# A change to a kernel

A Trainium2 kernel in Tile. Each change is traced through the code before it is run; then its result is given, and at the end why.

## The inputs

From the reference program:

~~~python
D_MODEL = 1024
BATCH = 1
SEQ = 512
DEPTH = 4
N_MIXERS = 3
D_FF = 4 * D_MODEL
Q_BLOCK = 128
ROPE_BASE = 10000.0
EPS = 1e-6
NEG_INF = -1e30
MLA_HEADS = 8
MLA_Q_RANK = 256
MLA_KV_RANK = 128
MLA_NOPE = 128
MLA_ROPE = 64
MLA_V = 128
SB_HEADS = 16
SB_HEAD_DIM = D_MODEL // SB_HEADS
RET_HEADS = 4
RET_KEY_DIM = D_MODEL // RET_HEADS
RET_VAL_DIM = 2 * D_MODEL // RET_HEADS
RET_CHUNK = 128
N_MLA_LAYERS = (DEPTH + 2) // 3
N_SB_LAYERS = (DEPTH + 1) // 3
N_RET_LAYERS = DEPTH // 3
kernel_name = "hybrid_mla_stickbreak_retention_trunk"
_drawn_inputs = setup_inputs
def setup_inputs(seed: int = 0) -> dict:
    key = jax.random.key(seed)
    ks = jax.random.split(key, 24)
    def dense(k, shape, fan_in, gain=1.0):
        return jax.random.normal(k, shape, jnp.float32) * (gain * fan_in ** -0.5)
    def gains(k, shape):
        return 1.0 + 0.05 * jax.random.normal(k, shape, jnp.float32)
    hk = RET_HEADS * RET_KEY_DIM
    hv = RET_HEADS * RET_VAL_DIM
    return {
        "x": jax.random.normal(ks[0], (BATCH, SEQ, D_MODEL), jnp.float32),
        "c": jax.random.normal(ks[1], (BATCH, D_MODEL), jnp.float32),
        "positions": jnp.broadcast_to(jnp.arange(SEQ, dtype=jnp.int32), (BATCH, SEQ)),
        "ada_w": dense(ks[2], (DEPTH, D_MODEL, 6 * D_MODEL), D_MODEL, 0.5),
        "ada_b": 0.01 * jax.random.normal(ks[3], (DEPTH, 6 * D_MODEL), jnp.float32),
        "norm_g": gains(ks[4], (DEPTH, 4, D_MODEL)),
        "ffn_w1": dense(ks[5], (DEPTH, D_MODEL, D_FF), D_MODEL),
        "ffn_w2": dense(ks[6], (DEPTH, D_FF, D_MODEL), D_FF),
        "mla_w_in": dense(ks[7], (N_MLA_LAYERS, D_MODEL, MLA_Q_RANK + MLA_KV_RANK + MLA_ROPE), D_MODEL),
        "mla_q_norm": gains(ks[8], (N_MLA_LAYERS, MLA_Q_RANK)),
        "mla_kv_norm": gains(ks[9], (N_MLA_LAYERS, MLA_KV_RANK)),
        "mla_w_q_up": dense(ks[10], (N_MLA_LAYERS, MLA_Q_RANK, MLA_HEADS * (MLA_NOPE + MLA_ROPE)), MLA_Q_RANK),
        "mla_w_kv_up": dense(ks[11], (N_MLA_LAYERS, MLA_KV_RANK, MLA_HEADS * (MLA_NOPE + MLA_V)), MLA_KV_RANK),
        "mla_w_out": dense(ks[12], (N_MLA_LAYERS, MLA_HEADS * MLA_V, D_MODEL), MLA_HEADS * MLA_V),
        "sb_w_in": dense(ks[13], (N_SB_LAYERS, D_MODEL, 3 * SB_HEADS * SB_HEAD_DIM), D_MODEL),
        "sb_w_out": dense(ks[14], (N_SB_LAYERS, SB_HEADS * SB_HEAD_DIM, D_MODEL), SB_HEADS * SB_HEAD_DIM),
        "ret_w_in": dense(ks[15], (N_RET_LAYERS, D_MODEL, 2 * hk + 2 * hv), D_MODEL),
        "ret_gn_g": gains(ks[16], (N_RET_LAYERS, hv)),
        "ret_w_out": dense(ks[17], (N_RET_LAYERS, hv, D_MODEL), hv),
    }
def setup_inputs(seed=0):
    import zlib
    import numpy as np
    out = dict(_drawn_inputs(seed))
    spreads = {}
    factors = {'mla_q_norm': 7.699, 'ret_gn_g': 4.521}
    for name, (base, spread) in spreads.items():
        noise = np.random.default_rng([zlib.crc32(name.encode()), seed]).standard_normal(out[name].shape)
        drawn = base * np.exp(spread * noise) if base else spread * noise
        out[name] = __import__('jax').numpy.asarray(drawn.astype(out[name].dtype))
    for name, factor in factors.items():
        out[name] = (out[name] * factor).astype(out[name].dtype)
    return out
~~~

## The kernel

This version passes the check below.

~~~python
from contextlib import ExitStack
import concourse.bass as bass
import concourse.tile as tile
from concourse import mybir
from concourse.masks import make_identity
from concourse._compat import with_exitstack
F32 = mybir.dt.float32
F32R = mybir.dt.float32r
I32 = mybir.dt.int32
AF = mybir.ActivationFunctionType
ALU = mybir.AluOpType
P = 128
S = 512
D = 1024
TB = S // P
KB = D // P
DFF = 4 * D
EPS = 1e-6
NEG = -1e30
MIXERS = ("mla", "sb", "ret", "mla")
MLA_SCALE = float(192.0 ** -0.5)
SB_SCALE = 0.125
NU = 52
INV_2PI = 0.15915494309189535
MAGIC = 12582912.0
TWO_PI = (6.28125, 0.0019350051879882812, 3.019916050561733e-07)
PI_LO = 3.1415925
class Trunk:
    def __init__(self, ctx, tc, ins, out, mixers):
        self.tc, self.nc = tc, tc.nc
        self.out, self.mixers = out, mixers
        self.__dict__.update({"d_" + k: v for k, v in ins.items()})
        pool = lambda name, bufs, **kw: ctx.enter_context(tc.tile_pool(name=name, bufs=bufs, **kw))
        self.cp = pool("const", 1)
        self.upool = pool("u", NU)
        self.rawp = pool("raw", 4)
        self.whp = pool("wh", 5)
        self.wlp = pool("wl", 5)
        self.rowp = pool("rows", 1)
        self.gp = pool("gains", 1)
        self.dp = pool("spill", 1, space=bass.MemoryType.DRAM)
        self.adap = pool("ada", 2)
        self.stp = pool("st", 12)
        self.ropep = pool("rope", 1)
        self.psp = {"acc": pool("ps4", 4, space=bass.MemoryType.PSUM)}
        self.psp["mmp"] = pool("psm", 2, space=bass.MemoryType.PSUM)
        self.psp["trp"] = pool("pst", 2, space=bass.MemoryType.PSUM)
    def u(self, dtype=F32, name="u"):
        return self.upool.tile([P, 512], dtype, tag="u", name=name)
    def st(self, n, name="st"):
        return self.stp.tile([P, 8], F32, tag="st", name=name)[:, 0:n]
    def bank(self, name):
        return self.psp[name].tile([P, 512], F32, tag="ps", name=name)
    def acc(self):
        return self.bank("acc")
    def mmp(self):
        return self.bank("mmp")
    def trp(self):
        return self.bank("trp")
    def split(self, hi, lo, src):
        self.nc.scalar.copy(hi, src)
        self.nc.vector.tensor_sub(lo, src, hi.bitcast(F32))
    def mm3(self, ps, l, r, start, stop):
        mm = self.nc.tensor.matmul
        first = mm(ps, l[0], r[0], start=start, stop=False)
        mm(ps, l[0], r[1], start=False, stop=False)
        mm(ps, l[1], r[0], start=False, stop=stop)
        return first
    def load_w(self, src, shape, gain=None):
        a, b = shape
        raw = self.rawp.tile([P, 1024], F32, tag="raw", name="raw")
        rv = raw[:, 0:a * b].rearrange("p (a b) -> p a b", a=a)
        self.nc.sync.dma_start(out=rv, in_=src)
        hi = self.whp.tile([P, 1024], F32R, tag="wh", name="wh")
        lo = self.wlp.tile([P, 1024], F32R, tag="wl", name="wl")
        hv = hi[:, 0:a * b].rearrange("p (a b) -> p a b", a=a)
        lv = lo[:, 0:a * b].rearrange("p (a b) -> p a b", a=a)
        if gain is None:
            self.split(hi[:, 0:a * b], lo[:, 0:a * b], raw[:, 0:a * b])
        else:
            for i in range(a):
                self.nc.scalar.activation(hv[:, i], rv[:, i], AF.Copy, scale=gain[:, i:i + 1])
                self.nc.vector.scalar_tensor_tensor(
                    lv[:, i], rv[:, i], gain[:, i:i + 1], hv[:, i].bitcast(F32), ALU.mult, ALU.subtract)
        return hv, lv
    def rstd(self, ss, n_inv=1.0, ss2=None):
        w = ss.shape[-1]
        v, r = self.st(w, "var"), self.st(w, "rstd")
        if ss2 is not None:
            self.nc.gpsimd.tensor_scalar(v, ss, ss2, EPS, ALU.add, ALU.add)
        else:
            self.nc.gpsimd.tensor_scalar(v, ss, n_inv, EPS, ALU.mult, ALU.add)
        self.nc.gpsimd.tensor_tensor(r, v, self.mhalf[:, 0:w], ALU.pow)
        return r
    def sumsq(self, src, acc_out, scale=1.0):
        junk = self.junkp.tile([P, 512], F32, tag="junk", name="junk")
        self.nc.scalar.activation(junk[:, 0:src.shape[-1]], src, AF.Square, scale=scale, accum_out=acc_out)
    def setup(self, ctx):
        nc, cp = self.nc, self.cp
        self.junkp = ctx.enter_context(self.tc.tile_pool(name="junk", bufs=1))
        cT = cp.tile([P, KB], F32, name="cT")
        nc.sync.dma_start(out=cT, in_=self.d_c.rearrange("o (kb p) -> p (o kb)", p=P))
        pos_i = cp.tile([P, TB], I32, name="pos_i")
        nc.sync.dma_start(out=pos_i, in_=self.d_positions.rearrange("o (tb p) -> p (o tb)", p=P))
        self.freq = cp.tile([P, 4], F32, name="freq")
        nc.sync.dma_start(out=self.freq, in_=self.d_freq)
        self.ident = cp.tile([P, P], F32, name="ident")
        make_identity(nc, self.ident)
        self.onesf = cp.tile([P, P], F32, name="onesf")
        nc.vector.memset(self.onesf, 1.0)
        self.ones = cp.tile([P, P], F32R, name="ones")
        nc.vector.tensor_copy(self.ones, self.onesf)
        self.mhalf = cp.tile([P, 8], F32, name="mhalf")
        nc.vector.memset(self.mhalf, -0.5)
        csg = cp.tile([P, KB], F32, name="csg")
        nc.scalar.activation(csg, cT, AF.Sigmoid)
        self.cond = cp.tile([P, KB], F32, name="cond")
        nc.vector.tensor_mul(self.cond, cT, csg)
        self.binit, self.nbias = [], 0
        for i in range(2):
            b = cp.tile([P, 512], F32, name=f"binit{i}")
            nc.gpsimd.memset(b, 0.0)
            self.binit.append(b)
        self.posc = cp.tile([P, TB], F32, name="posc")
        nc.vector.tensor_copy(self.posc, pos_i)
        self.mask = cp.tile([P, 512], F32, name="mask")
        nc.gpsimd.memset(self.mask, 0.0)
        nc.gpsimd.affine_select(out=self.mask[:, 384:512], in_=self.mask[:, 384:512], pattern=[[-1, P]],
                                compare_op=ALU.is_ge, fill=NEG, base=0, channel_multiplier=1)
        self.smask = cp.tile([P, P], F32, name="smask")
        nc.gpsimd.memset(self.smask, 0.0)
        nc.gpsimd.affine_select(out=self.smask, in_=self.smask, pattern=[[-1, P]],
                                compare_op=ALU.is_ge, fill=NEG, base=-1, channel_multiplier=1)
    def load_x(self):
        xv = self.d_x.rearrange("o (tb p) d -> p (o tb) d", p=P)
        self.xd = None
        self.x = [[self.u(name="x") for _ in (0, 1)] for _ in range(TB)]
        for tb in range(TB):
            for k in (0, 1):
                self.nc.sync.dma_start(out=self.x[tb][k], in_=xv[:, tb, k * 512:k * 512 + 512])
    def spill_x(self):
        if self.xd is None:
            self.xd = []
            return
        self.xd = [[self.dp.tile([P, 512], F32, tag=f"x{tb}{k}", name=f"x{tb}{k}") for k in (0, 1)]
                   for tb in range(TB)]
        for tb in range(TB):
            for k in (0, 1):
                self.nc.sync.dma_start(out=self.xd[tb][k], in_=self.x[tb][k])
        self.x = None
    def reload_x(self, after):
        self.x = [[self.u(name="x") for _ in (0, 1)] for _ in range(TB)]
        xv = self.d_x.rearrange("o (tb p) d -> p (o tb) d", p=P)
        for tb in range(TB):
            for k in (0, 1):
                src = self.xd[tb][k] if self.xd else xv[:, tb, k * 512:k * 512 + 512]
                self.after(self.nc.sync.dma_start(out=self.x[tb][k], in_=src), after)
    def after(self, ins, first):
        self.tc.add_manual_dep(ins.ins, first.ins.name, mybir.DependencyInfo(
            mybir.DependencyClass.NoSync, mybir.DependencyReason.SCHED_ONLY), reason="room on chip")
    def ada_group(self, l, col, finish, n_pe=0):
        nc = self.nc
        b = self.binit[self.nbias % 2]
        self.nbias += 1
        nc.sync.dma_start(out=b[0:1, :], in_=self.d_ada_b[l:l + 1, col:col + 512])
        w = self.d_ada_w[l].rearrange("(kb p) n -> p kb n", p=P)
        a = self.adap.tile([P, 512], F32, tag="acc", name="adaacc")
        ps = self.trp() if n_pe else None
        n_dve = KB - n_pe
        for c in range(4):
            raw = self.rawp.tile([P, 1024], F32, tag="raw", name="adaraw")
            rv = raw.rearrange("p (a b) -> p a b", a=2)
            nc.sync.dma_start(out=rv, in_=w[:, 2 * c:2 * c + 2, col:col + 512])
            for i in range(2):
                kb = 2 * c + i
                if kb < n_dve:
                    nc.vector.scalar_tensor_tensor(
                        a, rv[:, i], self.cond[:, kb:kb + 1], b if kb == 0 else a, ALU.mult, ALU.add)
                else:
                    cb = self.condb[:, kb * P - 512:kb * P - 384]
                    nc.tensor.matmul(ps, cb, rv[:, i], start=kb == n_dve, stop=False)
            if c < 3:
                yield
        hi = self.adap.tile([P, 512], F32R, tag="ahi", name="ahi", bufs=1)
        lo = self.adap.tile([P, 512], F32R, tag="alo", name="alo", bufs=1)
        self.split(hi, lo, a)
        ps = ps or self.trp()
        nc.tensor.matmul(ps, self.ones, hi, start=n_pe == 0, stop=False)
        nc.tensor.matmul(ps, self.ones, lo, start=False, stop=True)
        finish(ps)
    ROWS = {"S": 1, "sh": 0, "G": 2}
    def row_finish(self, name, l, part, half, ps, dst, parts):
        nc = self.nc
        if name == "sh":
            nc.scalar.copy(dst, ps[0:parts])
            return
        i = 2 * part + (name == "G")
        g = self.gp.tile([P, 512], F32, tag="g", name="grow")[0:parts]
        src = self.d_norm_g[l, i:i + 1, half * 512:half * 512 + 512]
        nc.sync.dma_start(out=g, in_=src.broadcast_to([parts, 512]))
        if name == "S":
            nc.vector.scalar_tensor_tensor(dst, ps[0:parts], 1.0, g, ALU.add, ALU.mult)
        else:
            nc.vector.tensor_mul(dst, ps[0:parts], g)
    def new_row(self, name):
        return self.rowp.tile([P, D], F32, tag=name, name="row" + name)
    def ada_direct(self, l, part, names, rows, n_pe):
        for name in names:
            rows[name] = self.new_row(name)
            for half in (0, 1):
                cols = slice(half * 512, half * 512 + 512)
                for _ in self.ada_group(l, (3 * part + self.ROWS[name]) * D + half * 512, lambda ps: self.row_finish(
                        name, l, part, half, ps, rows[name][:, cols], P), n_pe):
                    pass
    def ada_steps(self, l, parts, n_pe=0):
        parked = {p: {n: self.dp.tile([1, D], F32, tag=f"row{l}{p}{n}", name=f"row{l}{p}{n}") for n in self.ROWS}
                  for p in parts}
        def go():
            for p in parts:
                for name in ("S", "sh", "G"):
                    for half in (0, 1):
                        cols = slice(half * 512, half * 512 + 512)
                        t = self.gp.tile([P, 512], F32, tag="ro", name="rowout")[0:1]
                        yield from self.ada_group(l, (3 * p + self.ROWS[name]) * D + half * 512,
                                                  lambda ps: self.row_finish(name, l, p, half, ps, t, 1), n_pe)
                        self.nc.sync.dma_start(out=parked[p][name][:, cols], in_=t)
                        yield
        return parked, go()
    def load_rows(self, parked, names, rows):
        for n in names:
            rows[n] = self.new_row(n)
            self.nc.sync.dma_start(out=rows[n], in_=parked[n].broadcast_to([P, D]))
    def new_h(self):
        self.h = [(self.u(F32R, "hh"), self.u(F32R, "hl")) for _ in range(KB)]
    def pre_norm_tb(self, rows, tb):
        nc = self.nc
        if tb == 0:
            self.new_h()
        xs = self.x[tb]
        ss = self.st(2, "ssx")
        xg = []
        for k in (0, 1):
            self.sumsq(xs[k], ss[:, k:k + 1], scale=1.0 / 32.0)
            t = self.u(name="xg")
            nc.vector.tensor_mul(t, xs[k], rows["S"][:, k * 512:k * 512 + 512])
            xg.append(t)
        r = self.rstd(ss[:, 0:1], ss2=ss[:, 1:2])
        for k in (0, 1):
            nc.vector.scalar_tensor_tensor(
                xg[k], xg[k], r, rows["sh"][:, k * 512:k * 512 + 512], ALU.mult, ALU.add)
            ps = self.trp()
            for j in range(4):
                nc.tensor.transpose(ps[:, j * P:j * P + P], xg[k][:, j * P:j * P + P], self.ident)
            for j in range(4):
                hh, hl = self.h[4 * k + j]
                self.split(hh[:, tb * P:tb * P + P], hl[:, tb * P:tb * P + P], ps[:, j * P:j * P + P])
    def y_half(self, G, tb, half, ps, ypart, st):
        nc = self.nc
        g = G[:, half * 512:half * 512 + 512]
        if ypart is None:
            self.sumsq(ps, st[:, half:half + 1], scale=1.0 / 32.0)
            yg = self.u(name="yg")
            nc.vector.tensor_mul(yg, ps, g)
        else:
            yg = ypart
            nc.vector.tensor_add(yg, ps, yg)
            self.sumsq(yg, st[:, half:half + 1], scale=1.0 / 32.0)
            nc.vector.tensor_mul(yg, yg, g)
        return yg
    def post_norm_tb(self, tb, ygs, st):
        r = self.rstd(st[:, 0:1], ss2=st[:, 1:2])
        for k in (0, 1):
            x = self.x[tb][k]
            self.nc.vector.scalar_tensor_tensor(x, ygs[k], r, x, ALU.mult, ALU.add)
    def out_proj(self, G, lhs, wsrc, nkb, ypart, tail, gain=None, reload=False):
        before, each = tail
        before()
        ygs = [[None, None] for _ in range(TB)]
        sts = [self.st(2, "ssy") for _ in range(TB)]
        for half in (0, 1):
            accs = [self.acc() for _ in range(TB)]
            tail_kb = 8 if half == 1 else 0
            for kb in range(0, nkb - tail_kb, 2):
                w = self.load_w(wsrc(kb, half), (2, 512), None if gain is None else gain[:, kb:kb + 2])
                for i in (0, 1):
                    l = lhs(kb + i)
                    for tb in range(TB):
                        sl = slice(tb * P, tb * P + P)
                        first = self.mm3(accs[tb], (l[0][:, sl], l[1][:, sl]), (w[0][:, i], w[1][:, i]),
                                         kb + i == 0, kb + i == nkb - 1)
                        if reload and kb == nkb - 6 and tb == 0:
                            reload = self.reload_x(first)
            if half == 0:
                for tb in range(TB):
                    ygs[tb][0] = self.y_half(G, tb, 0, accs[tb], ypart and ypart[tb][0], sts[tb])
            else:
                ws = [self.load_w(wsrc(kb, half), (2, 512), None if gain is None else gain[:, kb:kb + 2]) for kb in range(nkb - tail_kb, nkb, 2)]
                for tb in range(TB):
                    sl = slice(tb * P, tb * P + P)
                    for kb in range(nkb - tail_kb, nkb):
                        w = ws[(kb - nkb + tail_kb) // 2]
                        i = kb % 2
                        l = lhs(kb)
                        self.mm3(accs[tb], (l[0][:, sl], l[1][:, sl]), (w[0][:, i], w[1][:, i]),
                                 kb == 0, kb == nkb - 1)
                    ygs[tb][1] = self.y_half(G, tb, 1, accs[tb], ypart and ypart[tb][1], sts[tb])
                    self.post_norm_tb(tb, ygs[tb], sts[tb])
                    each(tb)
    def ffn(self, l, rows, tail, bg, tables):
        nc = self.nc
        w1 = self.d_ffn_w1[l].rearrange("(kb p) f -> p kb f", p=P)
        w2 = self.d_ffn_w2[l].rearrange("(fb p) n -> p fb n", p=P)
        h = self.h
        ypart = None
        for q in range(4):
            h1 = []
            def ffn1(fb, w, parts):
                if len(h1) <= fb:
                    h1.append((self.u(F32R, "h1h"), self.u(F32R, "h1l")))
                hh, hl = h1[fb]
                for sl in parts:
                    n = sl.stop - sl.start
                    ps = self.mmp()[:, 0:n]
                    for kb in range(KB):
                        self.mm3(ps, (w[0][:, kb], w[1][:, kb]), (h[kb][0][:, sl], h[kb][1][:, sl]),
                                 kb == 0, kb == KB - 1)
                    r = self.u(name="relu")[:, 0:n]
                    nc.scalar.activation(r, ps, AF.Relu)
                    nc.vector.tensor_mul(r, ps, r)
                    self.split(hh[:, sl], hl[:, sl], r)
            def wq(fb):
                f0 = (8 * q + fb) * P
                w = self.load_w(w1[:, :, f0:f0 + P], (KB, P))
                next(bg, None)
                return w
            fb = 0
            if q == 0:
                ws = [wq(i) for i in range(4)]
                for sl in (slice(0, 256), slice(256, 512)):
                    for i in range(4):
                        ffn1(i, ws[i], [sl])
                fb = 4
            while fb < 8:
                ffn1(fb, wq(fb), [slice(0, 512)])
                fb += 1
                if q == 1 and fb == 4:
                    tables()
            src = lambda kb, half: w2[:, 8 * q + kb:8 * q + kb + 2, half * 512:half * 512 + 512]
            if q < 3:
                if q == 0:
                    ypart = [[None, None] for _ in range(TB)]
                for half in (0, 1):
                    accs = [self.acc() for _ in range(TB)]
                    for kb in range(0, 8, 2):
                        w = self.load_w(src(kb, half), (2, 512))
                        next(bg, None)
                        for i in (0, 1):
                            for tb in range(TB):
                                sl = slice(tb * P, tb * P + P)
                                self.mm3(accs[tb], (h1[kb + i][0][:, sl], h1[kb + i][1][:, sl]),
                                         (w[0][:, i], w[1][:, i]), kb + i == 0, kb + i == 7)
                    for tb in range(TB):
                        if q == 0:
                            ypart[tb][half] = self.u(name="y")
                            nc.scalar.copy(ypart[tb][half], accs[tb])
                        else:
                            nc.vector.tensor_add(ypart[tb][half], accs[tb], ypart[tb][half])
            else:
                self.out_proj(rows["G"], lambda kb: h1[kb], src, 8, ypart, tail)
    def sincos(self, a, n, sin_out, cos_out):
        nc = self.nc
        g = nc.vector
        k, t = (self.u(name="ropet")[:, 0:n] for _ in range(2))
        for unit in (4096.0, 1.0):
            g.tensor_scalar(k, a, INV_2PI / unit, MAGIC, ALU.mult, ALU.add)
            g.tensor_scalar(k, k, -MAGIC, None, ALU.add)
            for c in TWO_PI:
                g.tensor_scalar(t, k, -c * unit, None, ALU.mult)
                nc.vector.tensor_add(a, a, t)
        g.tensor_scalar(a, a, PI_LO, -PI_LO, ALU.min, ALU.max)
        nc.scalar.activation(sin_out, a, AF.Sin)
        nc.scalar.activation(t, a, AF.Sin, scale=0.5)
        nc.vector.tensor_mul(t, t, t)
        g.tensor_scalar(cos_out, t, -2.0, 1.0, ALU.mult, ALU.add)
    def rope_T(self, col):
        nc = self.nc
        pi = self.u(I32, "posi")
        nc.sync.dma_start(out=pi, in_=self.d_positions.broadcast_to([P, S]))
        a = self.u(name="angle")
        nc.vector.tensor_copy(a, pi)
        nc.vector.tensor_scalar(a, a, self.freq[:, col:col + 1], None, ALU.mult)
        self.sn = self.ropep.tile([P, S], F32, tag="sinT", name="sinT")
        self.cs = self.ropep.tile([P, S], F32, tag="cosT", name="cosT")
        self.sincos(a, S, self.sn, self.cs)
    def ret_tables(self):
        self.rope_T(1)
    def mla_tables(self):
        nc = self.nc
        self.rope_T(0)
        nc.vector.tensor_scalar(self.sn, self.sn, self.freq[:, 2:3], None, ALU.mult)
        frow = self.ropep.tile([P, 32], F32, tag="frow", name="frow")
        nc.sync.dma_start(out=frow, in_=self.d_freq_row.broadcast_to([P, 32]))
        self.snk = self.ropep.tile([P, TB, 64], F32, tag="snk", name="snk")
        self.csk = self.ropep.tile([P, TB, 64], F32, tag="csk", name="csk")
        a, sk, ck = (self.u(name="ropek")[:, 0:128] for _ in range(3))
        for tb in range(TB):
            nc.vector.tensor_scalar(a[:, tb * 32:tb * 32 + 32], frow, self.posc[:, tb:tb + 1], None, ALU.mult)
        self.sincos(a, 128, sk, ck)
        skv, ckv = (t.rearrange("p (t c) -> p t c", t=TB) for t in (sk, ck))
        for o, sign in ((0, -1.0), (32, 1.0)):
            nc.vector.tensor_scalar(self.snk[:, :, o:o + 32], skv, sign, None, ALU.mult)
            nc.vector.tensor_scalar(self.csk[:, :, o:o + 32], ckv, 1.0, None, ALU.mult)
    def mla(self, j, rows, tail, bg, begin):
        nc = self.nc
        h = self.h
        w_in = self.d_mla_w_in[j].rearrange("(kb p) n -> p kb n", p=P)
        wi = [self.load_w(w_in[:, 2 * c:2 * c + 2, :], (2, 448)) for c in range(4)]
        gq = self.ropep.tile([P, 2], F32, tag="gq", name="gq")
        nc.sync.dma_start(out=gq, in_=self.d_mla_q_norm[j].rearrange("(kb p) -> p kb", p=P))
        gkv = self.ropep.tile([P, 1], F32, tag="gkv", name="gkv")
        nc.sync.dma_start(out=gkv, in_=self.d_mla_kv_norm[j].rearrange("(p o) -> p o", o=1))
        sn, cs = self.sn, self.cs
        begin()
        lat = [self.u(name="lat") for _ in range(TB)]
        for tb in range(TB):
            sl = slice(tb * P, tb * P + P)
            ps = self.acc()
            for kb in range(KB):
                w = wi[kb // 2]
                i = kb % 2
                self.mm3(ps[:, 0:448], (h[kb][0][:, sl], h[kb][1][:, sl]), (w[0][:, i], w[1][:, i]),
                         kb == 0, kb == KB - 1)
            sq, skv_ = self.st(1, "ssq"), self.st(1, "sskv")
            self.sumsq(ps[:, 0:256], sq, 1.0 / 16.0)
            self.sumsq(ps[:, 256:384], skv_)
            rq, rkv = self.rstd(sq), self.rstd(skv_, 1.0 / 128.0)
            l = lat[tb]
            nc.vector.tensor_scalar(l[:, 0:256], ps[:, 0:256], rq, None, ALU.mult)
            nc.vector.tensor_scalar(l[:, 256:384], ps[:, 256:384], rkv, None, ALU.mult)
            t = self.junkp.tile([P, 64], F32, tag="kpe", name="kpe")
            kp = ps[:, 384:448]
            swap = kp.rearrange("p (a c) -> p a c", a=2)[:, ::-1, :]
            nc.vector.tensor_mul(t.rearrange("p (a c) -> p a c", a=2), swap,
                                 self.snk[:, tb].rearrange("p (a c) -> p a c", a=2))
            nc.vector.tensor_mul(l[:, 384:448], kp, self.csk[:, tb])
            nc.vector.tensor_add(l[:, 448:512], l[:, 384:448], t)
            nc.vector.tensor_add(l[:, 384:448], l[:, 384:448], t)
        latT = [None] * 4
        for b in (2, 0, 1, 3):
            ps = self.trp()
            for tb in range(TB):
                nc.tensor.transpose(ps[:, tb * P:tb * P + P], lat[tb][:, b * P:b * P + P], self.ident)
            latT[b] = (self.u(F32R, "lath"), self.u(F32R, "latl"))
            self.split(latT[b][0], latT[b][1], ps)
        qT, kvT, kpT = latT[0:2], latT[2], latT[3]
        wq = self.d_mla_w_q_up[j].rearrange("(kb p) n -> p kb n", p=P)
        wkv = self.d_mla_w_kv_up[j].rearrange("p (o n) -> p o n", o=1)
        H = [{} for _ in range(8)]
        grp, pair = {}, {}
        def A(hd):
            s, e = H[hd], hd % 2
            if hd % 4 == 0:
                wk = self.load_w(wkv[:, :, hd * 256:hd * 256 + 1024], (1, 1024), gain=gkv)
                grp["wk"] = [w[:, 0].rearrange("p (h t c) -> p h t c", h=4, t=2) for w in wk]
                grp["V"] = []
            wk = grp["wk"]
            psk = self.mmp()
            self.mm3(psk, (wk[0][:, hd % 4, 0], wk[1][:, hd % 4, 0]), kvT, True, True)
            s["k"] = (self.u(F32R, "knh"), self.u(F32R, "knl"))
            self.split(s["k"][0], s["k"][1], psk)
            if e == 0:
                pair["w"], pe, sw = self.load_wq(wq[:, :, hd * 192:hd * 192 + 384], gq)
                ps1, ps2 = self.mmp(), self.mmp()
                for ps, x in ((ps1, pe), (ps2, sw)):
                    for kb in (0, 1):
                        self.mm3(ps, (x[0][:, kb], x[1][:, kb]), qT[kb], kb == 0, kb == 1)
                t1, t2 = self.u(name="qpe1"), self.u(name="qpe2")
                nc.vector.tensor_mul(t1, ps1, cs)
                nc.vector.tensor_mul(t2, ps2, sn)
                nc.vector.tensor_add(t1, t1, t2)
                for i in (0, 1):
                    t = self.u(F32R, "qpe")
                    own, other = (slice(0, 64), slice(64, 128)) if i == 0 else (slice(64, 128), slice(0, 64))
                    nc.scalar.copy(t[own], t1[own])
                    nc.vector.tensor_sub(t[other], t1[own], t[own].bitcast(F32))
                    H[hd + i]["qp"] = t
            wv = pair["w"]
            psq = self.mmp()
            for kb in (0, 1):
                self.mm3(psq, (wv[0][:, kb, e], wv[1][:, kb, e]), qT[kb], kb == 0, kb == 1)
            s["q"] = (self.u(F32R, "qnh"), self.u(F32R, "qnl"))
            self.split(s["q"][0], s["q"][1], psq)
            if hd % 4 == 0:
                for tb in range(TB):
                    sl = slice(tb * P, tb * P + P)
                    ps = self.mmp()
                    self.mm3(ps, (kvT[0][:, sl], kvT[1][:, sl]), (wk[0][:, :, 1], wk[1][:, :, 1]), True, True)
                    v = (self.u(F32R, "vh"), self.u(F32R, "vl"))
                    self.split(v[0], v[1], ps)
                    grp["V"].append(v)
            s["V"] = [tuple(x[:, hd % 4 * P:hd % 4 * P + P] for x in v) for v in grp["V"]]
        def B(hd):
            s = H[hd]
            s["rows"], s["z"] = self.softmax_rows(s["q"], s["k"], s["qp"], kpT)
        def B2(hd):
            s = H[hd]
            r = self.st(4, "rz")
            nc.vector.reciprocal(r, s["z"])
            for qb, e in enumerate(s["rows"]):
                nc.vector.tensor_scalar(e, e, r[:, qb:qb + 1], None, ALU.mult)
        def C1(hd):
            H[hd]["pT"] = self.to_T(H[hd]["rows"])
        def C2(hd):
            s = H[hd]
            ps = self.mmp()
            self.av(ps, s["V"], s["pT"])
            s["o"] = self.u(name="oT")
            nc.scalar.copy(s["o"], ps)
        self.pipeline(8, A, B, B2, C1, C2, bg)
        wo = self.d_mla_w_out[j].rearrange("(kb p) n -> p kb n", p=P)
        self.proj_out_T([s["o"] for s in H], wo, rows, tail)
    def pipeline(self, n, A, B, B2, C1, C2, bg):
        A(0)
        for t in range(n + 2):
            if 1 <= t <= n:
                B2(t - 1)
            if t < n:
                B(t)
            if t + 1 < n:
                A(t + 1)
            if t >= 2:
                C2(t - 2)
            if 1 <= t <= n:
                C1(t - 1)
            for _ in range(3):
                next(bg, None)
        for _ in bg:
            pass
    def load_wq(self, src, gain):
        nc = self.nc
        raw = self.rawp.tile([P, 1024], F32, tag="raw", name="raw")
        rv = raw[:, 0:768].rearrange("p (k h c) -> p k h c", k=2, h=2)
        nc.sync.dma_start(out=raw[:, 0:768].rearrange("p (k c) -> p k c", k=2), in_=src)
        parts = [self.whp.tile([P, 1024], F32R, tag="wh", name="wh"),
                 self.wlp.tile([P, 1024], F32R, tag="wl", name="wl")]
        views = [t.rearrange("p (k c) -> p k c", k=2) for t in parts]
        for k in (0, 1):
            g = gain[:, k:k + 1]
            for c0, c1, o0, o1 in ((0, P, 0, 256), (P, 192, 256, 384)):
                hi, lo = (v[:, k, o0:o1].rearrange("p (h c) -> p h c", h=2) for v in views)
                nc.scalar.activation(hi, rv[:, k, :, c0:c1], AF.Copy, scale=g)
                nc.vector.scalar_tensor_tensor(lo, rv[:, k, :, c0:c1], g, hi.bitcast(F32), ALU.mult, ALU.subtract)
            for v in views:
                a = v[:, k, 256:384].rearrange("p (h t c) -> p h t c", h=2, t=2)
                b = v[:, k, 384:512].rearrange("p (h t c) -> p h t c", h=2, t=2)
                for t in (0, 1):
                    nc.gpsimd.tensor_scalar(b[:, :, t], a[:, :, 1 - t].bitcast(F32), 1.0, None, ALU.mult)
        return ([v[:, :, 0:256].rearrange("p k (h c) -> p k h c", h=2) for v in views],
                [v[:, :, 256:384] for v in views], [v[:, :, 384:512] for v in views])
    def proj_out_T(self, oT, wo, rows, tail, gain=None):
        parts = {}
        def lhs(kb):
            if kb not in parts:
                parts[kb] = (self.u(F32R, "oh"), self.u(F32R, "ol"))
                self.split(parts[kb][0], parts[kb][1], oT[kb])
            return parts[kb]
        self.out_proj(rows["G"], lhs, lambda kb, half: wo[:, kb:kb + 2, half * 512:half * 512 + 512],
                      len(oT), None, tail, gain, reload=True)
    def softmax_rows(self, qn, kn, qp, kpT):
        nc = self.nc
        mm = nc.tensor.matmul
        rows = []
        m, z = self.st(4, "max"), self.st(4, "sum")
        for qb in range(TB):
            n = (qb + 1) * P
            sl = slice(qb * P, qb * P + P)
            ps = self.acc()[:, 0:n]
            self.mm3(ps, (qn[0][:, sl], qn[1][:, sl]), (kn[0][:, 0:n], kn[1][:, 0:n]), True, False)
            mm(ps, qp[:, sl], kpT[0][:, 0:n], start=False, stop=False)
            mm(ps, qp[:, sl], kpT[1][:, 0:n], start=False, stop=True)
            if qb == 0:
                t = self.u(name="probs")
                e = t[:, 0:P]
            elif qb == 1:
                e = t[:, P:3 * P]
            else:
                e = self.u(name="probs")[:, 0:n]
            nc.vector.tensor_tensor_reduce(e, ps, self.mask[:, 384 - qb * P:512], 1.0, NEG, ALU.add, ALU.max,
                                           m[:, qb:qb + 1])
            rows.append(e)
        nc.gpsimd.tensor_scalar(m, m, -MLA_SCALE, None, ALU.mult)
        for qb, e in enumerate(rows):
            nc.scalar.activation(e, e, AF.Exp, bias=m[:, qb:qb + 1], scale=MLA_SCALE, accum_out=z[:, qb:qb + 1])
        return rows, z
    def to_T(self, rows):
        nc = self.nc
        out = []
        for g in (0, 1):
            banks = []
            for kbs in ([0, 1],) if g == 0 else ([0, 1], [2, 3]):
                ps = self.trp()
                off, spans = 0, []
                for kb in kbs:
                    start = off
                    for qb in (2 * g, 2 * g + 1):
                        if qb >= kb:
                            nc.tensor.transpose(ps[:, off:off + P], rows[qb][:, kb * P:kb * P + P], self.ident)
                            off += P
                    spans.append((start, off))
                hi, lo = self.u(F32R, "pTh"), self.u(F32R, "pTl")
                self.split(hi[:, 0:off], lo[:, 0:off], ps[:, 0:off])
                for a, b in spans:
                    banks.append((hi[:, a:b], lo[:, a:b], 256 * (g + 1) - (b - a)))
            out.append(banks)
        return out
    def av(self, ps, V, pT):
        mm = self.nc.tensor.matmul
        for banks in pT:
            calls = []
            for kb, (hi, lo, q0) in enumerate(banks):
                n = hi.shape[-1]
                o = ps[:, q0:q0 + n]
                calls.append([(o, V[kb][0], hi), (o, V[kb][0], lo), (o, V[kb][1], hi)])
            full = [c for cs_ in calls if cs_[0][2].shape[-1] == 256 for c in cs_]
            part = [c for cs_ in calls if cs_[0][2].shape[-1] != 256 for c in cs_]
            order = full[:1] + part + full[1:]
            for i, (o, l, r) in enumerate(order):
                mm(o, l, r, start=i == 0, stop=i == len(order) - 1)
    def sb(self, j, rows_, tail, bg, begin):
        nc = self.nc
        mm = nc.tensor.matmul
        h = self.h
        w = self.d_sb_w_in[j].rearrange("(kb p) n -> p kb n", p=P)
        lo_, hi_ = slice(0, 64), slice(64, 128)
        wv, V, vs = {}, {}, {}
        Q, K, O = {}, {}, {}
        def v_piece(g, tb):
            if tb == 0:
                wv[g] = [self.load_w(w[:, 4 * c:4 * c + 4, 2 * D + g * 256:2 * D + g * 256 + 256], (4, 256))
                         for c in (0, 1)]
                V[g] = [(self.u(F32R, "vh"), self.u(F32R, "vl")) for _ in range(2)]
                vs[g] = []
            sl = slice(tb * P, tb * P + P)
            ps = self.mmp()[:, 0:256]
            for kb in range(KB):
                c, i = kb // 4, kb % 4
                self.mm3(ps, (h[kb][0][:, sl], h[kb][1][:, sl]), (wv[g][c][0][:, i], wv[g][c][1][:, i]),
                         kb == 0, kb == KB - 1)
            cols = slice(256 * (tb % 2), 256 * (tb % 2) + 256)
            v = tuple(x[:, cols] for x in V[g][tb // 2])
            self.split(v[0], v[1], ps)
            vs[g].append(v)
        def proj(p, off):
            wc = self.load_w(w[:, :, off + p * P:off + p * P + P], (KB, P))
            ps = self.mmp()
            for kb in range(KB):
                self.mm3(ps, (wc[0][:, kb], wc[1][:, kb]), h[kb], kb == 0, kb == KB - 1)
            return ps
        def q_piece(p):
            q = proj(p, 0)
            for e in (0, 1):
                own, other = (lo_, hi_) if e == 0 else (hi_, lo_)
                t = self.u(F32R, "qst")
                nc.scalar.copy(t[own], q[own])
                nc.vector.tensor_sub(t[other], q[own], t[own].bitcast(F32))
                Q[2 * p + e] = t
        def k_piece(p):
            k = proj(p, D)
            klo = self.u(F32R, "klo")
            for e in (0, 1):
                own, other = (lo_, hi_) if e == 0 else (hi_, lo_)
                t = self.u(F32R, "kst")
                nc.scalar.copy(t[own], k[own])
                nc.scalar.copy(t[other], k[own])
                nc.vector.tensor_sub(klo[own], k[own], t[own].bitcast(F32))
                K[2 * p + e] = (t, klo)
        def A(hd):
            if hd == 0:
                for tb in range(TB):
                    v_piece(0, tb)
                begin()
                q_piece(0)
                k_piece(0)
            else:
                p = (hd + 1) // 2
                if p < 8:
                    q_piece(p) if hd % 2 == 1 else k_piece(p)
                g = (hd + 3) // 4
                if g < 4:
                    v_piece(g, (hd + 3) % 4)
        rows = {}
        def B(hd):
            own = lo_ if hd % 2 == 0 else hi_
            q, (k, klo) = Q[hd], K[hd]
            banks = [self.acc() for _ in range(3)]
            for qb in range(TB):
                n = (qb + 1) * P
                sl = slice(qb * P, qb * P + P)
                ps = (banks[0][:, 0:P], banks[0][:, P:3 * P], banks[1][:, 0:n], banks[2][:, 0:n])[qb]
                mm(ps, q[:, sl], k[:, 0:n], start=True, stop=False)
                mm(ps, q[own, sl], klo[own, 0:n], start=False, stop=True)
                nc.vector.tensor_add(ps[:, n - P:n], ps[:, n - P:n], self.smask)
            rows[hd] = []
            for bank, wd in zip(banks, (384, 384, 512)):
                u, b = self.u(name="u"), self.u(name="b")
                nc.scalar.activation(u[:, 0:wd], bank[:, 0:wd], AF.Sigmoid, scale=-SB_SCALE)
                nc.scalar.activation(b[:, 0:wd], bank[:, 0:wd], AF.Sigmoid, scale=SB_SCALE)
                rows[hd] += [(u[:, 0:P], b[:, 0:P]), (u[:, P:384], b[:, P:384])] if len(rows[hd]) == 0 else \
                    [(u[:, 0:wd], b[:, 0:wd])]
        def B2(hd):
            for uv, bv in rows[hd]:
                m = uv.shape[-1]
                rv = uv[:, ::-1]
                nc.vector.tensor_tensor_scan(rv, rv, rv, 1.0, ALU.mult, ALU.bypass)
                nc.vector.tensor_mul(bv[:, 0:m - 1], bv[:, 0:m - 1], uv[:, 1:m])
            rows[hd] = [bv for _, bv in rows[hd]]
        pT = {}
        def C1(hd):
            pT[hd] = self.to_T(rows.pop(hd))
        def C2(hd):
            ps = self.mmp()
            c = hd % 4 * 64
            self.av(ps[0:64], [tuple(x[:, c:c + 64] for x in v) for v in vs[hd // 4]], pT.pop(hd))
            if hd % 2 == 0:
                O[hd // 2] = self.u(name="oT")
            nc.scalar.copy(O[hd // 2][lo_ if hd % 2 == 0 else hi_], ps[0:64])
        self.pipeline(16, A, B, B2, C1, C2, bg)
        wo = self.d_sb_w_out[j].rearrange("(kb p) n -> p kb n", p=P)
        self.proj_out_T([O[p] for p in range(8)], wo, rows_, tail)
    def ret(self, j, rows, tail, bg, begin):
        nc = self.nc
        h = self.h
        w = self.d_ret_w_in[j].rearrange("(kb p) n -> p kb n", p=P)
        gn = self.ropep.tile([P, 16], F32, tag="gn", name="gn")
        nc.sync.dma_start(out=gn, in_=self.d_ret_gn_g[j].rearrange("(vb p) -> p vb", p=P))
        sn, cs = self.sn, self.cs
        oT = []
        def tok_proj(col, evac):
            ws = [self.load_w(w[:, 2 * c:2 * c + 2, col:col + 512], (2, 512)) for c in range(4)]
            for tb in range(TB):
                sl = slice(tb * P, tb * P + P)
                ps = self.acc()
                for kb in range(KB):
                    wc = ws[kb // 2]
                    self.mm3(ps, (h[kb][0][:, sl], h[kb][1][:, sl]), (wc[0][:, kb % 2], wc[1][:, kb % 2]),
                             kb == 0, kb == KB - 1)
                evac(ps)
        def values(hd):
            V = []
            def ev(ps):
                V.append((self.u(F32R, "vh"), self.u(F32R, "vl")))
                self.split(V[-1][0], V[-1][1], ps)
            tok_proj(2 * D + hd * 512, ev)
            return V
        def gates(hd):
            sg = []
            def ev(ps):
                t = self.u(name="sg")
                nc.scalar.activation(t, ps, AF.Sigmoid)
                nc.vector.tensor_mul(t, ps, t)
                sg.append(t)
            tok_proj(4 * D + hd * 512, ev)
            return sg
        def rotated(hd, off):
            pss = []
            for half in (0, 1):
                c0 = off + hd * 256 + half * P
                wc = self.load_w(w[:, :, c0:c0 + P], (KB, P))
                ps = self.mmp()
                for kb in range(KB):
                    self.mm3(ps, (wc[0][:, kb], wc[1][:, kb]), h[kb], kb == 0, kb == KB - 1)
                pss.append(ps)
            t = [self.u(name="rt") for _ in range(4)]
            nc.vector.tensor_mul(t[0], pss[0], cs)
            nc.vector.tensor_mul(t[2], pss[0], sn)
            nc.vector.tensor_mul(t[1], pss[1], sn)
            nc.vector.tensor_mul(t[3], pss[1], cs)
            nc.vector.tensor_sub(t[0], t[0], t[1])
            nc.vector.tensor_add(t[2], t[2], t[3])
            out = []
            for r in (t[0], t[2]):
                out.append((self.u(F32R, "rh"), self.u(F32R, "rl")))
                self.split(out[-1][0], out[-1][1], r)
            return out
        def decayed(hd, q, k):
            tabs = [self.u(name="dec")[:, 0:384], self.u(name="dec")]
            nc.sync.dma_start(out=tabs[0], in_=self.d_decay[hd, :, 0:384])
            nc.sync.dma_start(out=tabs[1], in_=self.d_decay[hd, :, 384:896])
            sc = {}
            for g in (0, 1):
                for jbs in ([0, 1],) if g == 0 else ([0, 1], [2, 3]):
                    ps = self.acc()
                    off = 0
                    for jb in jbs:
                        i0 = max(256 * g, jb * P)
                        n = 256 * (g + 1) - i0
                        js = slice(jb * P, jb * P + P)
                        for d in (0, 1):
                            self.mm3(ps[:, off:off + n], (k[d][0][:, js], k[d][1][:, js]),
                                     (q[d][0][:, i0:i0 + n], q[d][1][:, i0:i0 + n]), d == 0, d == 1)
                        sc[jb, g] = (off, i0)
                        off += n
                    t = self.u(name="sct")
                    nc.vector.tensor_mul(t[:, 0:off], ps[:, 0:off], tabs[off == 512])
                    parts = (self.u(F32R, "sch"), self.u(F32R, "scl"))
                    self.split(parts[0][:, 0:off], parts[1][:, 0:off], t[:, 0:off])
                    for jb in jbs:
                        sc[jb, g] += parts
            return sc
        def mix(sc, V, sg):
            og = []
            for ib in range(TB):
                ps = self.acc()
                for jb in range(ib + 1):
                    off, i0, sh, sl = sc[jb, ib // 2]
                    a = off + ib * P - i0
                    self.mm3(ps, (sh[:, a:a + P], sl[:, a:a + P]), V[jb], jb == 0, jb == ib)
                ss = self.st(1, "sso")
                self.sumsq(ps, ss)
                r = self.rstd(ss, 1.0 / 512.0)
                nc.vector.scalar_tensor_tensor(sg[ib], ps, r, sg[ib], ALU.mult, ALU.mult)
                og.append(sg[ib])
            return og
        def turned(og):
            for vb in range(4):
                ps = self.trp()
                for tb in range(TB):
                    nc.tensor.transpose(ps[:, tb * P:tb * P + P], og[tb][:, vb * P:vb * P + P], self.ident)
                o = self.u(name="oT")
                nc.scalar.copy(o, ps)
                oT.append(o)
        og = None
        for hd in range(4):
            V = values(hd) if hd == 0 else None
            if hd == 0:
                begin()
            q = rotated(hd, 0)
            if og:
                turned(og)
            k = rotated(hd, D)
            if V is None:
                V = values(hd)
            sc = decayed(hd, q, k)
            sg = gates(hd)
            og = mix(sc, V, sg)
            for _ in range(6):
                next(bg, None)
        turned(og)
        for _ in bg:
            pass
        wo = self.d_ret_w_out[j].rearrange("(kb p) n -> p kb n", p=P)
        self.proj_out_T(oT, wo, rows, tail, gain=gn)
    def run(self, ctx):
        nc = self.nc
        self.setup(ctx)
        mixers = self.mixers
        kinds = {"mla": self.mla, "sb": self.sb, "ret": self.ret}
        tables = {"mla": self.mla_tables, "sb": lambda: None, "ret": self.ret_tables}
        self.condb = self.u(name="condb")
        for i in range(4):
            nc.vector.tensor_scalar(self.condb[:, i * P:i * P + P], self.onesf, self.cond[:, 4 + i:5 + i], None, ALU.mult)
        tables[mixers[0]]()
        rows = {}
        self.ada_direct(0, 0, ["S"], rows, 4)
        self.load_x()
        self.ada_direct(0, 0, ["sh"], rows, 4)
        for tb in range(TB):
            self.pre_norm_tb(rows, tb)
        begin = lambda: (self.spill_x(), self.ada_direct(0, 0, ["G"], rows, 4))
        seen = {}
        parked, bg = self.ada_steps(0, (1,), 3)
        for l, kind in enumerate(mixers):
            j = seen[kind] = seen.get(kind, -1) + 1
            frows = {}
            def to_ffn(tb):
                self.pre_norm_tb(frows, tb)
            kinds[kind](j, rows, (lambda p=parked[1], r=frows: self.load_rows(p, ["S", "sh"], r), to_ffn), bg, begin)
            self.load_rows(parked[1], ["G"], frows)
            if l + 1 == len(mixers):
                ov = self.out.rearrange("o (tb p) d -> p (o tb) d", p=P)
                def done(tb):
                    for k in (0, 1):
                        nc.sync.dma_start(out=ov[:, tb, k * 512:k * 512 + 512], in_=self.x[tb][k])
                self.ffn(l, frows, (lambda: None, done), iter(()), lambda: None)
                break
            parked, bg = self.ada_steps(l + 1, (0, 1))
            arows = {}
            def to_mixer(tb):
                self.pre_norm_tb(arows, tb)
            self.ffn(l, frows, (lambda p=parked[0], r=arows: self.load_rows(p, ["S", "sh"], r), to_mixer), bg,
                     tables[mixers[l + 1]])
            rows, bg = arows, iter(())
            begin = lambda p=parked[0], r=arows: (self.spill_x(), self.load_rows(p, ["G"], r))
@with_exitstack
def trunk_kernel(ctx: ExitStack, tc: tile.TileContext, ins, out, mixers=MIXERS):
    Trunk(ctx, tc, ins, out, mixers).run(ctx)
def shape_constants():
    import numpy as np
    def inv_freq(dim):
        return np.power(10000.0, -np.arange(0, dim, 2) / dim).astype(np.float32)
    f64, f256 = inv_freq(64), inv_freq(256)
    freq = np.zeros((128, 4), np.float32)
    freq[:, 0] = np.tile(f64, 4)
    freq[:, 1] = f256
    freq[:, 2] = np.tile(np.repeat(np.array([-1.0, 1.0], np.float32), 32), 2)
    diff = np.arange(512)[None, :] - np.arange(128)[:, None]
    decay = np.zeros((4, 128, 896), np.float32)
    for hd in range(4):
        t = np.where(diff >= 0, (1.0 - 2.0 ** (-5.0 - hd)) ** np.maximum(diff, 0) / 16.0, 0.0).astype(np.float32)
        decay[hd] = np.concatenate([t[:, 0:256], t[:, 0:128], t[:, 256:512], t[:, 128:384]], axis=1)
    return {"freq": freq, "freq_row": f64[None, :], "decay": decay}
_INS = ['x', 'c', 'positions', 'ada_w', 'ada_b', 'norm_g', 'ffn_w1', 'ffn_w2', 'mla_w_in', 'mla_q_norm',
        'mla_kv_norm', 'mla_w_q_up', 'mla_w_kv_up', 'mla_w_out', 'sb_w_in', 'sb_w_out', 'ret_w_in', 'ret_gn_g',
        'ret_w_out']
_OUTS = [((1, 512, 1024), 'float32')]
def kernel(**inputs):
    import numpy as _np
    import concourse.bacc as _bacc
    import concourse.tile as _tile
    from concourse import mybir as _mybir
    from concourse.bass_utils import run_bass_kernel_spmd as _run
    nc = _bacc.Bacc("TRN2", target_bir_lowering=False, num_devices=1)
    arrays, args = {}, {}
    given = {name: _np.ascontiguousarray(inputs[name]) for name in _INS}
    given.update(shape_constants())
    for name, a in given.items():
        arrays[f"in_{name}_dram"] = a
        args[name] = nc.dram_tensor(f"in_{name}_dram", a.shape, _mybir.dt.from_np(a.dtype), kind="ExternalInput").ap()
    outs = []
    for i, (shape, dtype) in enumerate(_OUTS):
        dt = _mybir.dt.from_np(_np.dtype(dtype))
        outs.append(nc.dram_tensor(f"out_{i}_dram", shape, dt, kind="ExternalOutput").ap())
    with _tile.TileContext(nc) as tc:
        trunk_kernel(tc, args, outs[0])
    r = _run(nc, [arrays], core_ids=[0])
    got = tuple(r.results[0][f"out_{i}_dram"] for i in range(len(_OUTS)))
    return got[0]
~~~

## The check

Each version is built for the chip and then run in the instruction-level simulator with its race detector on. The run must end, and the outputs must be finite and agree with the reference within bounds. A version can fail by a data race, a semaphore race, a deadlock, NaN or inf, wrong values, a read of memory that it has not written, or a refusal by the build. The simulator fills memory that was never written with NaN and refuses most reads of bytes that still belong to an earlier tile. Tile gives a tile its slot at its first write; tiles of one tag take their slots in the order in which the code first writes them, while other ready work may be reordered; a deadlock over slots is found when the kernel is built.

## Change 1, to the kernel above

~~~diff
--- before.py
+++ after.py
@@ -42,8 +42,8 @@
         self.adap = pool("ada", 2)
         self.stp = pool("st", 12)
         self.ropep = pool("rope", 1)
-        self.psp = {"acc": pool("ps4", 4, space=bass.MemoryType.PSUM)}
-        self.psp["mmp"] = pool("psm", 2, space=bass.MemoryType.PSUM)
+        self.psp = {"acc": pool("ps4", 3, space=bass.MemoryType.PSUM)}
+        self.psp["mmp"] = pool("psm", 3, space=bass.MemoryType.PSUM)
         self.psp["trp"] = pool("pst", 2, space=bass.MemoryType.PSUM)
     def u(self, dtype=F32, name="u"):
         return self.upool.tile([P, 512], dtype, tag="u", name=name)
~~~

### Trace

1. Hunk 1, line 1: pool `ps4` (tag `ps`, reached by `acc()`) goes from 4 slots to 3. Line 2: pool `psm` (tag `ps`, reached by `mmp()`) goes from 2 slots to 3. `pst` stays at 2. No shape, index, engine or semaphore is written differently.

2. Space. Each tile is `[P, 512]` F32, which is 2048 bytes per partition, one bank. The old sum is 4 + 2 + 2 = 8 banks and the new one is 3 + 3 + 2 = 8. The Trainium skill's PSUM page gives 8 banks of 2 KiB per partition, so the allocation fits exactly. No refusal over space.

3. `mmp` with 3 slots. In `A` of `mla`, `ps1, ps2 = self.mmp(), self.mmp()` holds two, each read by a `tensor_mul` before release. `rotated` in `ret` holds two in `pss`. An extra slot removes no room from any user. This half of the change only adds slack.

4. Sequential users of `acc`. `mla` takes one `ps = self.acc()` per `tb`, drained by `sumsq`, `tensor_scalar` and `tensor_mul`. `softmax_rows` takes one per `qb`, drained by `tensor_tensor_reduce`. `tok_proj`, `mix` and `decayed` also finish one before they need another. Three slots serve all of these.

5. `B` in `sb`: `banks = [self.acc() for _ in range(3)]`. Its three tiles fill the pool exactly. Head hd+1 waits for the Sigmoid reads of head hd, whose input depends only on matmuls and the `smask` add of head hd; their outputs also need slots of tag `u`, which the change leaves as they were. No cycle forms, only less overlap.

6. Users that hold four: `accs = [self.acc() for _ in range(TB)]` in `ffn` and `out_proj`. With `kb + i` = 0 the inner loop runs tb = 0, 1, 2, 3, so accs[0], accs[1], accs[2] take the three slots and accs[3] needs a fourth. Each earlier tile is freed only after its evacuation, which follows its `kb + i == nkb - 1` matmul. Question: can the others finish while accs[3] waits?

7. `ffn`, q < 3: `range(0, 8, 2)` gives 4 weight tiles, each in `wh` and `wl`, which have 5 slots each. If other ready matmuls may pass the blocked accs[3] one, accs[0] reaches kb 7 with the 4 weight tiles resident, is read by `nc.scalar.copy` or `tensor_add`, and frees a slot. accs[3] can then run. The nkb = 8 case is therefore survivable when such reordering happens; with strict order it would already stop. `proj_out_T` of `mla` and `sb` has the same count in half 0.

8. Half 1 of `out_proj` with nkb = 8: `tail_kb` = 8, the first loop is empty, and the `for tb` loop completes one accumulator before the next. accs[3] is first written after accs[0] has been consumed by `y_half`. That closes without trouble.

9. `ret`: `turned` appends 4 tiles for each of 4 heads, so `len(oT)` = 16 and nkb = 16. Half 0 has `tail_kb` = 0 and loops kb = 0, 2, ..., 14, eight weight tiles W0 to W7. Every W has matmuls into accs[3]. W0 to W4 fill the 5 `wh` slots and the 5 `wl` slots. W5 (kb 10) needs the slot of W0, whose release requires accs[3]'s matmuls at kb 0 and 1. Those need an `acc` slot, so one of accs[0..2] must be finished. accs[0] finishes at kb 15, which uses W7, behind W5. The cycle is W5 → accs[3] → accs[0] → W7 → W5.

10. Escape routes for that cycle: tiles of tag `ps` in `ps4` are first written in code order, so accs[3] cannot be deferred to reuse anything else, and `psm`'s free bank belongs to another pool. `rawp` with 4 slots only narrows prefetch further. Even the freest matmul order reaches at most kb 9 on accs[0..2]. Nothing breaks the loop.

11. Weighing. Data hazards do not arise, since the slot waits order reuse. The one fault is the slot cycle, certain on every schedule at the `ret` output projection, and possibly met sooner at the first four-accumulator loop with nkb = 8. It would be found while the kernel is being built, before any value is computed. The forecast is a deadlock over PSUM accumulator slots and weight slots.

Verdict before the run: it deadlocks (chance of passing: 3 in 100).

### Result

The version deadlocked.

~~~text
DeadlockException: Deadlock detected!
Tile grow_15272 (needed by I-15273, InstDMACopy from kernel.py::200) is waiting for a slot of tag 'g' of pool 'gains' (bufs=1); all of that tag's slots are held by grow_14874.
Tile rowG_14816 (needed by I-14817, InstDMACopy from kernel.py::232) is waiting for a slot of tag 'G' of pool 'rows' (bufs=1); all of that tag's slots are held by rowG_11746.
Tile wh_14186 (needed by I-14188, InstActivation from kernel.py::82) is waiting for a slot of tag 'wh' (without tag= or offset=, a tile's tag is its name) of pool 'wh' (bufs=5); all of that tag's slots are held by wh_13986, wh_14026, wh_14066, wh_14106, wh_14146.
Tile raw_14372 (needed by I-14373, InstDMACopy from kernel.py::73) is waiting for a slot of tag 'raw' (without tag= or offset=, a tile's tag is its name) of pool 'raw' (bufs=4); all of that tag's slots are held by raw_14184, raw_14240, raw_14280, raw_14340.
Tile acc_13983 (needed by I-14005, InstMatmult from kernel.py::65) is waiting for a slot of tag 'ps' of pool 'ps4' (bufs=3); all of that tag's slots are held by acc_13980, acc_13981, acc_13982.
If the tiles on a line above must be live at the same time, raise bufs= for their tag or give some of them another tag.
  line 933, in kernel: with _tile.TileContext(nc) as tc:
~~~

## Trying a fix

Step 9 found it. In the message wh_14186 is its W5, wh_13986 to wh_14146 are W0 to W4, and acc_13983 is accs[3], waiting on acc_13980 to acc_13982. A fourth bank is needed; `psm` has one idle in both four-accumulator loops, so both new pool sizes stay.

~~~diff
--- before.py
+++ after.py
@@ -279,5 +279,5 @@
         sts = [self.st(2, "ssy") for _ in range(TB)]
         for half in (0, 1):
-            accs = [self.acc() for _ in range(TB)]
+            accs = [self.acc() for _ in range(TB - 1)] + [self.mmp()]
             tail_kb = 8 if half == 1 else 0
             for kb in range(0, nkb - tail_kb, 2):
@@ -351,5 +351,5 @@
                     ypart = [[None, None] for _ in range(TB)]
                 for half in (0, 1):
-                    accs = [self.acc() for _ in range(TB)]
+                    accs = [self.acc() for _ in range(TB - 1)] + [self.mmp()]
                     for kb in range(0, 8, 2):
                         w = self.load_w(src(kb, half), (2, 512))
~~~

All four accumulators can now be live, so every weight tile is released after its own matmuls. The loops open no other `mmp` tile, and earlier ones are drained by preceding code; `B` in `sb` still needs exactly three `acc` tiles. PSUM stays at 3 + 3 + 2 = 8 banks, and shapes and sums are unchanged. The remaining risk is a second slot cycle from altered scheduling in the crowded `u` pool, which seems small. Chance of passing: 91 in 100.

The patched version passed the check.

The run confirms that the patched version builds and passes with both new pool sizes kept, though it was not run on a chip. The patch cures the slot cycle and adds no wait beyond slot reuse. It gives up part of the slack in `psm`, since `accs[3]` holds one of its three slots while either loop runs. The `ffn` hunk was not tested alone, so the run does not prove that it is needed.

## Why change 1 failed

The deciding rule comes from the check's text and the code: a slot is freed only after the last use of its tile, and tiles of one tag are first written in code order, so other ready work can pass a blocked tile only as far as its own slots reach. Before the change, `ps4` had a slot for each of the four accumulators, so each weight tile could finish its matmuls and be released in turn.

On a chip. The build stops while the instructions are being ordered, so no program exists and nothing reaches a chip.

The trace in hindsight. Step 9 decided it, and its count of 16 blocks (4 per head, 4 heads) holds, as does step 10's limit of kb 9 for W0 to W4.

The result settles the doubt left open in steps 7 and 11. The reported stop is in the `ret` projection, not at an earlier loop with nkb = 8 in `mla`, `sb` or `ffn`, where four weight tiles fit in five slots. Step 7 had left this conditional on reordering. The patched version keeps `ps4` at 3 slots and passes, so the fault lay in how many `acc` tiles one loop held open, not in the pool size by itself.

To carry over. When a PSUM pool is cut below the number of accumulators that one loop keeps open, count the weight tiles needed to finish one accumulator that the waiting accumulator must also read, and compare that count with the slots of the weight pool. Here eight tiles against five closed a cycle, while loops needing four tiles got past.
